# A change to a kernel

A Trainium2 kernel in raw Bass. Each change is traced through the code before it is run; then its result is given, and at the end why.

## The inputs

From the reference program:

~~~python
D_MODEL = 1024
BATCH = 1
SEQ = 1024
DEPTH = 1
DEC_BATCH = 1
DEC_SEQ = 64
PAST_LEN = 2048
CHUNK = 64
SB_HEADS = 16
SB_HEAD_DIM = 64
SB_WIDTH = SB_HEADS * SB_HEAD_DIM
SB_BLOCK = 128
GM_GROUPS = 8
GM_GROUP_DIM = 128
GM_WIDTH = GM_GROUPS * GM_GROUP_DIM
GM_CHUNK = 128
D_FF = 2816
CONV_WIDTH = 3
EPS = 1e-6
IN_WIDTH = 2 * GM_WIDTH + 3 * SB_WIDTH
kernel_name = "hybrid_stream_gmlp_stickbreak_convffn"
_drawn_inputs = setup_inputs
def setup_inputs(seed: int = 0) -> dict:
    key = jax.random.key(seed)
    ks = jax.random.split(key, 32)
    f32 = jnp.float32
    def nrm(k, shape, scale):
        return jax.random.normal(k, shape, f32) * scale
    def gain(k, shape):
        return 1.0 + 0.02 * jax.random.normal(k, shape, f32)
    L = DEPTH
    return {
        "x_prompt": nrm(ks[0], (BATCH, SEQ, D_MODEL), 1.0),
        "x_sample": nrm(ks[1], (DEC_BATCH, DEC_SEQ, D_MODEL), 1.0),
        "cache_sb_k": nrm(ks[2], (L, DEC_BATCH, PAST_LEN, SB_HEADS, SB_HEAD_DIM), 1.0),
        "cache_sb_v": nrm(ks[3], (L, DEC_BATCH, PAST_LEN, SB_HEADS, SB_HEAD_DIM), 1.0),
        "state_ffn_conv": nrm(ks[4], (L, DEC_BATCH, CONV_WIDTH - 1, 2 * D_FF), 1.0),
        "g_pre_mix": gain(ks[5], (L, D_MODEL)),
        "w_in": nrm(ks[6], (L, D_MODEL, IN_WIDTH), D_MODEL ** -0.5),
        "ln_v_g": gain(ks[7], (L, GM_WIDTH)),
        "ln_v_b": nrm(ks[8], (L, GM_WIDTH), 0.02),
        "w_s": nrm(ks[9], (L, GM_GROUPS, GM_CHUNK, GM_CHUNK), 0.5 * GM_CHUNK ** -0.5),
        "b_s": gain(ks[10], (L, GM_GROUPS, GM_CHUNK)),
        "w_gate": nrm(ks[11], (L, D_MODEL, 2 * D_MODEL), D_MODEL ** -0.5),
        "b_gate": nrm(ks[12], (L, 2 * D_MODEL), 0.01),
        "w_branch_a": nrm(ks[13], (L, GM_WIDTH, D_MODEL), GM_WIDTH ** -0.5),
        "w_branch_b": nrm(ks[14], (L, SB_WIDTH, D_MODEL), SB_WIDTH ** -0.5),
        "w_o": nrm(ks[15], (L, D_MODEL, D_MODEL), D_MODEL ** -0.5),
        "g_post_mix": gain(ks[16], (L, D_MODEL)),
        "g_pre_ffn": gain(ks[17], (L, D_MODEL)),
        "w_up": nrm(ks[18], (L, D_MODEL, 2 * D_FF), D_MODEL ** -0.5),
        "w_conv": nrm(ks[19], (L, CONV_WIDTH, 2 * D_FF), CONV_WIDTH ** -0.5),
        "b_conv": nrm(ks[20], (L, 2 * D_FF), 0.02),
        "w_down": nrm(ks[21], (L, D_FF, D_MODEL), D_FF ** -0.5),
        "g_post_ffn": gain(ks[22], (L, D_MODEL)),
    }
def setup_inputs(seed=0):
    import zlib
    import numpy as np
    out = dict(_drawn_inputs(seed))
    spreads = {}
    factors = {'ln_v_g': 22.955,
     'ln_v_b': 24.162,
     'b_s': 5.163,
     'b_gate': 8.0,
     'g_post_mix': 3.481,
     'g_pre_ffn': 2.776,
     'b_conv': 3.462,
     'g_post_ffn': 49.63,
     'cache_sb_k': 3.872}
    for name, (base, spread) in spreads.items():
        noise = np.random.default_rng([zlib.crc32(name.encode()), seed]).standard_normal(out[name].shape)
        drawn = base * np.exp(spread * noise) if base else spread * noise
        out[name] = __import__('jax').numpy.asarray(drawn.astype(out[name].dtype))
    for name, factor in factors.items():
        out[name] = (out[name] * factor).astype(out[name].dtype)
    return out
~~~

## The kernel

This version passes the check below. Parts that the changes do not touch are left out, as marked.

~~~python
from contextlib import ExitStack
import concourse.bass as bass
from concourse import mybir
from concourse.alu_op_type import AluOpType as ALU
ACT = mybir.ActivationFunctionType
F32 = mybir.dt.float32
F32R = mybir.dt.float32r
I32 = mybir.dt.int32
P = 128
D = 1024
KT = D // P
SEQ, DEC, PAST = 1024, 64, 2048
# ... lines 13 to 15 left out
FF = 2816
FT = FF // P
GAP = 2
COLS = GAP + SEQ + GAP + DEC
NCH = 3
CH = COLS // NCH
# ... lines 22 to 27 stand in the diff
def rows(m):
    return P if m < TILES - 1 else DEC
def col(m):
    return GAP + m * P if m < TILES - 1 else SCOL
class Place:
    def __init__(self, nc, start, size):
        self.nc, self.at, self.end = nc, start, start + size
    def __call__(self, name, shape, dtype=F32):
        size = 4
        for n in shape[1:]:
            size *= n
        t = self.nc.alloc_sbuf_tensor_at(name, shape, dtype, offset=self.at)
        self.at += (size + 31) // 32 * 32
        assert self.at <= self.end, (name, self.at - self.end)
        return t
class Sems:
    def __init__(self, nc, stack, phase):
        self.nc, self.phase, self.known = nc, phase, {}
        stack.callback(self.give_back)
# ... lines 47 to 49 left out
    def __call__(self, name):
        if name not in self.known:
            self.known[name] = self.nc.alloc_semaphore(f"{self.phase}_{name}")
        return self.known[name]
class Chain:
    def __init__(self, eng, sem, start=0):
        self.eng, self.sem, self.n = eng, sem, start
    def step(self, ins):
        self.n += 1
        ins.then_inc(self.sem, 1)
# ... lines 60 to 74 stand in the diff
    def split_one(self, pool, n, uses, slot, parity):
        pool.wait_ge(self.raw_ready[parity], (uses + 1) * 16)
        hold(pool, self.passed)
        self.nc.gpsimd.tensor_scalar(self.hi[:, slot, :], self.raw[:, parity, :], 1.0, 0.0,
                                     ALU.mult, ALU.add).then_inc(self.split, 1)
        pool.wait_ge(self.split, n * 2 + (self.CREDIT + 1))
        self.nc.gpsimd.tensor_tensor(self.lo[:, slot, :], self.raw[:, parity, :],
                                     self.hi[:, slot, :].bitcast(F32), ALU.subtract).then_inc(self.split, 1)
    def ready(self, pe, n):
        pe.wait_ge(self.split, n * 2 + (self.CREDIT + 2))
def hold(eng, passed):
    eng.sem_inc(passed)
def three_passes(nc, out, stat_hi, stat_lo, mov_hi, mov_lo, first, last):
    nc.tensor.matmul(out, stat_hi, mov_lo, start=first, stop=False)
# ... lines 89 to 106 left out
def build_layer(nc, a, o):
    base = (nc.sbuf_base + 63) // 64 * 64
    small = Place(nc, base, 3072)
    region = COLS * KT * 4 * 2
    r0 = base + 3072
    r1 = r0 + region
    rf = r1 + region
    f_size = nc.sbuf_usable_end - rf
    ident = small("ident", [P, P])
    par = small("par", [P, 512])
    def dram(name, shape):
        return nc.dram_tensor(name, shape, F32, kind="Internal").ap()
    u_dram = dram("u_scratch", (SEQ + DEC, D))
    q_dram = dram("q_scratch", (SEQ + DEC, D))
    ta_dram = dram("ta_scratch", (KT, P, COLS))
    gb_dram = dram("gb_scratch", (KT, P, COLS))
    x2_dram = dram("x2_scratch", (SEQ + DEC, D))
    def pair_of(name, start):
        pl = Place(nc, start, region)
        return pl(name + "_hi", [P, KT, COLS], F32R), pl(name + "_lo", [P, KT, COLS], F32R)
    hT = pair_of("hT", r0)
    yaT = pair_of("yaT", r1)
    ybT = pair_of("ybT", r0)
    mgT = pair_of("mergedT", r1)
    v_tok = nc.alloc_sbuf_tensor_at("v_tok", [P, TILES, D], F32, offset=rf)
    v_bytes = TILES * D * 4
    phase_project(nc, a, o, ident, par, hT, v_tok, u_dram, q_dram, r1, region, rf + v_bytes, f_size - v_bytes)
    phase_gating(nc, a, o, ident, par, v_tok, yaT, u_dram, rf + v_bytes, f_size - v_bytes)
    phase_gates(nc, a, par, hT, yaT, ta_dram, gb_dram, rf, f_size)
# ... lines 136 to 150 stand in the diff
        lnb = f("ln_b_row", [P, D])
        stage = f("stage", [P, 3, 512])
        ss = f("ss", [P, TILES])
        rstd = f("rstd", [P, TILES])
        tmp = f("rs_tmp", [P, TILES])
        stats = f("stats", [P, 2, 6])
        mv = f("mean_var", [P, TILES, 2])
        psA = ctx.enter_context(nc.psum_tensor("p1_psA", [P, 2, KT, P], F32))
        psB = ctx.enter_context(nc.psum_tensor("p1_psB", [P, 3, 512], F32))
        psP = ctx.enter_context(nc.psum_tensor("p1_psP", [P, 512], F32))
        x_tok = nc.alloc_sbuf_tensor_at("x_tok", [P, TILES, D], F32, offset=rf - TILES * D * 4)
        NM = 5
        NORM = 3
        with nc.Block() as block:
            @block.sync
            def _(sp):
                for m in range(TILES):
                    if m == NORM:
                        sp.dma_start(g_row[:, :], a["g_pre_mix"].to_broadcast([P, D])).then_inc(s("g_ready"), 16)
# ... lines 170 to 176 left out
            def _(pool):
                ring.start_pool(pool)
                nc.gpsimd.memset(ident[:], 0.0).then_inc(s("ident"), 1)
                pool.wait_ge(s("ident"), 1)
                nc.gpsimd.affine_select(out=ident[:], in_=ident[:], compare_op=ALU.not_equal, fill=1.0, base=0,
                                        pattern=[[-1, P]], channel_multiplier=1).then_inc(s("ident"), 1)
# ... lines 183 to 188 left out
            def _(pe):
                pe.sem_inc(s("proj_ready"), 2 * TILES)
                pe.wait_ge(s("ident"), 2)
# ... lines 192 to 206 left out
                with pe.Fori(0, NM) as i:
                    for c in range(2):
                        ring.ready(pe, i * 8 + 4 * c + 3)
                        for m in range(TILES):
                            n = c * TILES + m
                            pe.wait_ge(s("proj_free"), i * 2 * TILES + n + 1)
                            for k in range(KT):
                                slot, at = 4 * c + k // 2, (k % 2) * 512
# ... lines 215 to 220 left out
            def _(act):
                act.sem_inc(s("proj_free"), 3)
                for b in range(3):
                    act.sem_inc(s(f"stage_free{b}"), 16)
# ... lines 225 to 233 left out
                act.dma_start(lng[:, :], a["ln_v_g"].to_broadcast([P, D])).then_inc(s("ln_ready"), 16)
                act.dma_start(lnb[:, :], a["ln_v_b"].to_broadcast([P, D])).then_inc(s("ln_ready"), 16)
                act.wait_ge(s("ss_zero"), 1)
                def hi(m):
                    act.wait_ge(s("h_turned"), m + 1)
                    nc.scalar.activation(hT[0][:, :, col(m):col(m) + rows(m)], psA[:, m % 2, :, 0:rows(m)],
                                         ACT.Copy).then_inc(s("hT_hi"), 1)
# ... lines 241 to 283 left out
            def _(dve):
# ... lines 285 to 287 left out
                nc.vector.sem_inc(s("ss_zero"), 1)
                ch.step(clear_gaps(nc, nc.vector, *hT))
                def lo(m):
                    c = slice(col(m), col(m) + rows(m))
                    dve.wait_ge(s("hT_hi"), m + 1)
                    nc.vector.tensor_tensor(hT[1][:, :, c], psA[:, m % 2, :, 0:rows(m)], hT[0][:, :, c].bitcast(F32),
                                            ALU.subtract).then_inc(s("hT_lo"), 1)
                for m in range(TILES):
# ... lines 296 to 302 left out
                    nc.vector.scalar_tensor_tensor(out=x_tok[0:r, m, :], in0=x_tok[0:r, m, :], scalar=rstd[0:r, m:m + 1],
                                                   in1=g_row[0:r, :], op0=ALU.mult, op1=ALU.mult).then_inc(s("h_ready"), 1)
# ... lines 305 to 309 left out
                nc.vector.tensor_copy(par[:], psP[:]).then_inc(s("par_copied"), 1)
# ... lines 311 to 320 left out
                for m in range(TILES):
# ... lines 322 to 324 left out
                    nc.vector.scalar_tensor_tensor(out=v_tok[0:r, m, :], in0=v_tok[0:r, m, :], scalar=rstd[0:r, m:m + 1],
                                                   in1=lnb[0:r, :], op0=ALU.mult, op1=ALU.add).then_inc(s("v_normed"), 1)
def phase_gating(nc, a, o, ident, par, v_tok, yaT, u_dram, rf, rf_size):
    with ExitStack() as ctx:
# ... lines 329 to 336 left out
        with nc.Block() as block:
# ... lines 338 to 376 left out
            def _(act):
                act.wait_ge(s("ws_turned"), 1)
                nc.scalar.activation(wsT[:], psT[:, 0], ACT.Copy).then_inc(s("wsT_ready"), 1)
                for m in range(TILES):
                    act.wait_ge(s("ya_turned"), m + 1)
                    nc.scalar.activation(yaT[0][:, :, col(m):col(m) + rows(m)], psT[:, m % 2, :, 0:rows(m)],
                                         ACT.Copy).then_inc(s("yaT_hi"), 1)
            @block.vector
            def _(dve):
                clear_gaps(nc, nc.vector, *yaT).then_inc(s("gaps"), 1)
                def lo(m):
                    c = slice(col(m), col(m) + rows(m))
                    dve.wait_ge(s("yaT_hi"), m + 1)
                    nc.vector.tensor_tensor(yaT[1][:, :, c], psT[:, m % 2, :, 0:rows(m)], yaT[0][:, :, c].bitcast(F32),
                                            ALU.subtract).then_inc(s("yaT_lo"), 1)
                for m in range(TILES):
# ... lines 393 to 397 left out
                    nc.vector.tensor_tensor(ya[0:r, m % 2, :].rearrange("p (g c) -> p g c", g=GROUPS),
                                            psM[0:r, m % 2, :].rearrange("p (g c) -> p g c", g=GROUPS), bias,
                                            ALU.add).then_inc(s("biased"), 1)
                    dve.wait_ge(s("biased"), m + 1)
                    dve.wait_ge(s(f"u_ready{m % 2}"), 16 * (m // 2 + 1))
                    nc.vector.tensor_tensor(ya[0:r, m % 2, :], ya[0:r, m % 2, :], u[0:r, m % 2, :],
                                            ALU.mult).then_inc(s("ya_ready"), 1)
                    if m >= 1:
                        lo(m - 1)
                lo(TILES - 1)
def feature_product(nc, pe, out, ring, slot, act_pair):
    for ch in range(NCH):
        c = slice(ch * CH, (ch + 1) * CH)
        for k in range(KT):
            w = slice(k * P, (k + 1) * P)
            last = three_passes(nc, out[:, ch, 0:CH], ring.hi[:, slot, w], ring.lo[:, slot, w],
                                act_pair[0][:, k, c], act_pair[1][:, k, c], k == 0, k == KT - 1)
    return last
def by_chunks(t):
    return t.rearrange("p (n c) -> p n c", n=NCH)
def phase_gates(nc, a, par, hT, yaT, ta_dram, gb_dram, rf, rf_size):
    w_gate = a["w_gate"][0].rearrange("(k p) c -> p k c", p=P)
    w_a = a["w_branch_a"][0].rearrange("(k p) c -> p k c", p=P)
# ... lines 421 to 427 stand in the diff
        with nc.Block() as block:
            @block.sync
            def _(sp):
                with sp.Fori(0, KT // 2) as i:
                    for n in range(6):
                        kind, j = n % 3, i * 2 * P + (n // 3) * P
                        src = w_a[:, :, bass.ds(j, P)] if kind == 2 else w_gate[:, :, bass.ds(j + kind * D, P)]
                        ring.load(sp, i * 6 + n, n % 2, src, KT)
            @block.gpsimd
            def _(pool):
                ring.start_pool(pool)
                with pool.Fori(0, KT // 2) as i:
# ... lines 440 to 443 left out
            def _(pe):
                pe.sem_inc(s("product"), 6)
# ... lines 446 to 452 left out
            def _(act):
                act.sem_inc(s("ta_stored"), 16)
                act.sem_inc(s("gb_stored"), 16)
                with act.Fori(0, KT // 2) as i:
                    for u in range(2):
                        act.wait_ge(s("product"), i * 6 + (3 * u + 7))
                        act.wait_ge(s("ta_stored"), (i * 2 + (u + 1)) * 16)
                        nc.scalar.activation(by_chunks(ga[:, :]), ps[:, (3 * u) % 2, 0:NCH, 0:CH], ACT.Sigmoid,
                                             bias=par[:, bass.ds(i * 2 + (PAR["b_gate"] + u), 1)]).then_inc(s("gate"), 1)
                        act.wait_ge(s("product"), i * 6 + (3 * u + 8))
                        act.wait_ge(s("gb_stored"), (i * 2 + (u + 1)) * 16)
                        nc.scalar.activation(by_chunks(gb[:, :]), ps[:, (3 * u + 1) % 2, 0:NCH, 0:CH], ACT.Sigmoid,
                                             bias=par[:, bass.ds(i * 2 + (PAR["b_gate"] + KT + u), 1)]).then_inc(s("gate"), 1)
# ... lines 466 to 469 left out
                act.wait_ge(s("ta_stored"), 16 * (KT + 1))
                act.wait_ge(s("gb_stored"), 16 * (KT + 1))
            @block.vector
            def _(dve):
                dve.sem_inc(s("ps_free"), 2)
                with dve.Fori(0, KT // 2) as i:
                    for u in range(2):
                        dve.wait_ge(s("gate"), i * 4 + (2 * u + 1))
                        nc.vector.sem_inc(s("ps_free"), 1)
                        dve.wait_ge(s("gate"), i * 4 + (2 * u + 2))
                        nc.vector.sem_inc(s("ps_free"), 1)
                        dve.wait_ge(s("product"), i * 6 + (3 * u + 9))
                        nc.vector.tensor_tensor(by_chunks(ga[:, :]), ps[:, (3 * u + 2) % 2, 0:NCH, 0:CH],
                                                by_chunks(ga[:, :]), ALU.mult).then_inc(s("ta_ready"), 1)
                        dve.wait_ge(s("ta_ready"), i * 2 + (u + 1))
                        nc.vector.sem_inc(s("ps_free"), 1)
def phase_prompt_attention(nc, o, ident, ybT, q_dram, start, size):
    QT = SEQ // P
    STEPS = 2 * QT
    SCAN_LAG, WEIGH_LAG, TURN_LAG, AV_LAG = 1, 2, 3, 4
    ORDER = (0,1,3,5,7,6,4,2)
# ... lines 491 to 494 left out
    with ExitStack() as ctx:
# ... lines 496 to 533 left out
        with nc.Block() as block:
# ... lines 535 to 548 left out
            def _(pe):
# ... lines 550 to 557 left out
                def z(p, u):
                    i, par = ORDER[u % QT], u // QT
# ... lines 560 to 579 left out
                def av(p, u):
                    i, par = ORDER[u % QT], u // QT
                    g1 = groups_before(u + 1)
                    pe.wait_ge(s("aT_lo"), p * NG + (g1 + 2))
                    pe.wait_ge(s("v_split"), p * 4 + (2 * par + 2))
# ... lines 585 to 606 left out
                pe.sem_inc(s("av"), 2)
# ... lines 608 to 611 left out
            def _(act):
                def prep_hi(h, piece, par):
# ... lines 614 to 616 left out
                    nc.scalar.activation(dst, psP[:].rearrange("p t c -> p (t c)"), ACT.Copy).then_inc(s("prep_hi"), 1)
# ... lines 618 to 623 left out
                def split_hi(p, u):
# ... lines 625 to 627 left out
                    for g in range((i + 4) // 4):
                        n = min(4, i + 1 - 4 * g)
                        act.wait_ge(s("turned"), p * NG + (g0 + g + 1))
                        nc.scalar.activation(aT[:, u % 2, 4 * g:4 * g + n, 0, :], psT[:, (g0 + g) % 2, 0:n, :],
                                             ACT.Copy).then_inc(s("aT_hi"), 1)
                def y_low_rows(p, u):
                    act.wait_ge(s("av"), p * STEPS + (u + 3))
                    nc.scalar.activation(ytmp[:, u % 2, :], psY[64:128, 0:256], ACT.Copy).then_inc(s("y_low"), 1)
                def y_hi(p):
                    act.wait_ge(s("y"), (p + 1) * STEPS)
                    nc.scalar.activation(ybT[0][:, bass.ds(p, 1), GAP:GAP + SEQ].rearrange("p o c -> p (o c)"), yb[:, :],
                                         ACT.Copy).then_inc(s("yb_hi"), 1)
# ... lines 640 to 660 left out
                act.sem_inc(s("beta"), 2)
# ... lines 662 to 665 left out
            def _(pool):
                def split_v_hi(p, par, after):
# ... lines 668 to 671 left out
                    nc.gpsimd.tensor_scalar(v2[:, par, :, 0, :], raw_v[:, :, par * DH:(par + 1) * DH], 1.0, 0.0,
                                            ALU.mult, ALU.add).then_inc(s("v_split"), 1)
                def split_v_lo(h, par):
                    pool.wait_ge(s("v_split"), h * 2 + 1)
                    nc.gpsimd.tensor_tensor(v2[:, par, :, 1, :], raw_v[:, :, par * DH:(par + 1) * DH], v2[:, par, :, 0, :].bitcast(F32),
                                            ALU.subtract).then_inc(s("v_split"), 1)
# ... lines 678 to 687 left out
                def weigh(p, u):
# ... lines 689 to 691 left out
                    nc.gpsimd.tensor_tensor(wt[:, u % 8, 0:n - 1], wt[:, u % 8, 0:n - 1], rest[:, u % 2, 1:n],
                                            ALU.mult).then_inc(s("weights"), 1)
# ... lines 694 to 710 left out
                pool.sem_inc(s("weights"), 2)
# ... lines 712 to 715 left out
            def _(dve):
# ... lines 717 to 722 left out
                def prep_lo(h, piece, par):
# ... lines 724 to 727 left out
                    if which:
                        nc.vector.tensor_tensor(qT[64:128, par, c], flat[64:128, :], qT[64:128, par, c].bitcast(F32),
                                                ALU.subtract).then_inc(s("prep_lo"), 1)
# ... lines 731 to 748 left out
                def y_sum(p, u, wait_yb):
                    i, par = ORDER[u % QT], u // QT
# ... lines 751 to 793 left out
                dve.sem_inc(s("prep_lo"), 1)
                dve.sem_inc(s("scanned"), 4)
                dve.sem_inc(s("aT_lo"), 2)
                dve.sem_inc(s("y_first"), 1)
# ... lines 798 to 803 left out
def phase_sample_attention(nc, a, o, ident, ybT, q_dram, start, size):
# ... lines 805 to 815 left out
    with ExitStack() as ctx:
# ... lines 817 to 854 left out
        with nc.Block() as block:
            @block.sync
            def _(sp):
                def load(t, b, n):
                    c = bass.ds(t * P, P)
                    dst, sem = ((raw_k[:, b], f"raw_k{b}"), (raw_v, "raw_v"))[n]
                    past, new = caches[n]
                    sp.dma_start(dst[:, 0:TK - 1, :], past[:, :, c]).then_inc(s(sem), 16)
                    sp.dma_start(dst[0:DEC, TK - 1, :], new[:, c]).then_inc(s(sem), 16)
                    if not n:
                        sp.dma_start(raw_q[:, b, :], q_dram[SEQ:SEQ + DEC, c]).then_inc(s(sem), 16)
# ... lines 866 to 879 left out
            def _(pe):
                def bank_free(t, i):
                    before = [(t - 1, j) for j in range(len(ITEMS))] + [(t, j) for j in range(i)]
                    for at, j in reversed(before):
                        if j % BANKS == i % BANKS and has(at, ITEMS[j][0]) and (fixed(t) or i >= BANKS or ITEMS[j][0] == "K"):
                            kind, g = ITEMS[j]
                            pe.wait_ge(s(f"{kind}_lo"), count(at, kind, g) + (G if kind == "A" else 0))
# ... lines 887 to 907 left out
                def z(t, b, g):
# ... lines 909 to 914 left out
                    at = 0
# ... lines 916 to 946 left out
                pe.sem_inc(s("av"), 2)
                bodies(pe, step)
            @block.scalar
            def _(act):
# ... lines 951 to 978 left out
                def step(t, b):
# ... lines 980 to 986 left out
                    if has(t, "A"):
                        act.wait_ge(s("av"), t + 2)
                        nc.scalar.activation(ytmp[:], psY[:, P:2 * P], ACT.Copy).then_inc(s("y_low"), 1)
                        act.wait_ge(s("y_sum"), t * 2 + 2)
                        nc.scalar.activation(ybT[0][:, bass.ds(t - 1, 1), SCOL:COLS].rearrange("p o c -> p (o c)"), yb[:],
                                             ACT.Copy).then_inc(s("yb_hi"), 1)
                act.wait_ge(s("cleared"), 1)
                act.sem_inc(s("beta"), 2)
                bodies(act, step)
            @block.gpsimd
            def _(pool):
# ... lines 998 to 1012 left out
                pool.sem_inc(s("v_split"), 2)
# ... lines 1014 to 1031 left out
            def _(dve):
# ... lines 1033 to 1050 left out
                def scan(t, b):
# ... lines 1052 to 1054 left out
                    nc.vector.tensor_tensor(wt[:, b, new], wt[:, b, new], seen[:, 0, :], ALU.mult).then_inc(s("masked"), 1)
# ... lines 1056 to 1059 left out
                def weigh(t, b):
                    dve.wait_ge(s("masked"), t * 2 + 2)
                    dve.wait_ge(s("scanned"), t + 2)
                    nc.vector.tensor_tensor(wt[:, b, 0:KEYS - 1], wt[:, b, 0:KEYS - 1], rest[:, 1:KEYS],
                                            ALU.mult).then_inc(s("weights"), 1)
                def step(t, b):
# ... lines 1066 to 1073 left out
                    if has(t, "A"):
                        dve.wait_ge(s("y_low"), t)
                        for h in (slice(0, 64), slice(64, 128)):
                            nc.vector.tensor_tensor(yb[h, :], psY[h, h], ytmp[h, h], ALU.add).then_inc(s("y_sum"), 1)
                        dve.wait_ge(s("yb_hi"), t)
                        nc.vector.tensor_tensor(ybT[1][:, bass.ds(t - 1, 1), SCOL:COLS].rearrange("p o c -> p (o c)"), yb[:],
                                                ybT[0][:, bass.ds(t - 1, 1), SCOL:COLS].rearrange("p o c -> p (o c)").bitcast(F32),
                                                ALU.subtract).then_inc(s("yb_lo"), 1)
                dve.wait_ge(s("seen"), 6)
                dve.sem_inc(s("scanned"), 1)
                dve.sem_inc(s("weights"), 1)
                dve.sem_inc(s("A_lo"), G)
                dve.sem_inc(s("y_sum"), 2)
                nc.vector.memset(q_hi[:].bitcast(F32), 0.0)
                nc.vector.memset(q_lo[:].bitcast(F32), 0.0).then_inc(s("cleared"), 1)
                bodies(dve, step)
def phase_merge(nc, a, ybT, mgT, ta_dram, gb_dram, rf, rf_size):
    w_b = a["w_branch_b"][0].rearrange("(k p) c -> p k c", p=P)
# ... lines 1092 to 1098 stand in the diff
        U = 4
        with nc.Block() as block:
            @block.sync
            def _(sp):
                with sp.Fori(0, KT // U) as i:
                    for n in range(U):
                        ring.load(sp, i * U + n, n % 2, w_b[:, :, bass.ds(i * U * P + n * P, P)], KT)
            @block.gpsimd
            def _(pool):
                ring.start_pool(pool)
                with pool.Fori(0, KT // U) as i:
                    for n in range(U):
                        pool.wait_ge(s("product"), i * U + (n + 1))
                        ring.split_one(pool, i * U + n, i * 2 + n // 2, n, n % 2)
            @block.tensor
            def _(pe):
                pe.sem_inc(s("product"), U)
                with pe.Fori(0, KT // U) as i:
                    for n in range(U):
                        ring.ready(pe, i * U + n)
                        pe.wait_ge(s("gated"), i * U + (n + 1))
                        feature_product(nc, pe, ps[:, n % 2], ring, n, ybT).then_inc(s("product"), 1)
            @block.scalar
            def _(act):
                act.sem_inc(s("merged_hi"), 2)
                with act.Fori(0, KT // U) as i:
                    for n in range(U):
# ... lines 1126 to 1130 left out
                        nc.scalar.activation(mgT[0][:, bass.ds(j, 1), GAP:COLS].rearrange("p o c -> p (o c)"), ta[:, n % 2, GAP:COLS],
                                             ACT.Copy).then_inc(s("merged_hi"), 1)
            @block.vector
            def _(dve):
                dve.sem_inc(s("gated"), 2)
                dve.sem_inc(s("merged_lo"), 2)
                with dve.Fori(0, KT // U) as i:
                    for n in range(U):
# ... lines 1139 to 1142 left out
                        nc.vector.tensor_tensor(g, ps[:, n % 2, 0:NCH, 0:CH], g, ALU.mult).then_inc(s("gated"), 1)
                        dve.wait_ge(s("gated"), i * U + (n + 3))
                        dve.wait_ge(s(f"ta_ready{n % 2}"), (i * (U // 2) + (n // 2 + 1)) * 16)
                        nc.vector.tensor_tensor(ta[:, n % 2, :], ta[:, n % 2, :], gb[:, n % 2, :], ALU.add).then_inc(s("merged"), 1)
                        dve.wait_ge(s("merged"), i * U + (n + 1))
                        dve.wait_ge(s("merged_hi"), i * U + (n + 3))
# ... lines 1149 to 1172 stand in the diff
        ps = ctx.enter_context(nc.psum_tensor("p7_ps", [P, 2, D], F32))
        psT = ctx.enter_context(nc.psum_tensor("p7_psT", [P, 2, KT, P], F32))
        with nc.Block() as block:
            @block.sync
            def _(sp):
# ... lines 1178 to 1185 stand in the diff
                    if m >= 2:
                        sp.wait_ge(s("x2_ready"), m - 1)
                    src = a["x_prompt"][0, m * P:(m + 1) * P, :] if m < TILES - 1 else a["x_sample"][0]
# ... lines 1189 to 1194 stand in the diff
                pool.wait_ge(s("x2_stored0"), 16 * 5)
                pool.wait_ge(s("x2_stored1"), 16 * 4)
            @block.tensor
            def _(pe):
                def product(m):
                    for c in range(2):
                        if m >= 2 and c == 0:
                            pe.wait_ge(s("y_scaled"), m - 1)
                        for k in range(KT):
                            slot, at = 4 * c + k // 2, (k % 2) * 512
                            if m == 0 and k % 2 == 0:
                                pe.wait_ge(s("w_lo"), slot + 1)
                            last = three_passes(
                                nc, ps[0:rows(m), m % 2, c * 512:(c + 1) * 512], mgT[0][:, k, col(m):col(m) + rows(m)],
# ... lines 1209 to 1211 left out
                def turn(m):
# ... lines 1213 to 1215 left out
                    for k in range(KT):
                        last = nc.tensor.transpose(psT[:, m % 2, k, 0:rows(m)], h2[0:rows(m), m % 2, k * P:(k + 1) * P],
                                                   ident[0:rows(m), 0:rows(m)])
# ... lines 1219 to 1225 left out
            @block.scalar
            def _(act):
                def hi(m):
                    act.wait_ge(s("h2_turned"), m + 1)
                    nc.scalar.activation(h2T[0][:, :, col(m):col(m) + rows(m)], psT[:, m % 2, :, 0:rows(m)],
# ... lines 1231 to 1237 stand in the diff
                    act.wait_ge(s("product"), m + 1)
                    if m >= 2:
                        act.wait_ge(s("h2_ready"), m - 1)
                    nc.scalar.activation(junk[0:r, :], ps[0:r, m % 2, :], ACT.Square,
                                         accum_out=ss[0:r, m % 2, 0:1]).then_inc(s("squares"), 1)
                    act.wait_ge(s("squares"), 2 * m + 1)
                    if m >= LAG:
                        hi(m - LAG)
                    act.wait_ge(s("x2_ready"), m + 1)
                    nc.scalar.activation(junk[0:r, :], y[0:r, m % 2, :], ACT.Square,
                                         accum_out=ss[0:r, m % 2, 1:2]).then_inc(s("squares"), 1)
                    act.wait_ge(s("squares"), 2 * m + 2)
                for m in range(TILES - LAG, TILES):
                    hi(m)
            @block.vector
# ... lines 1253 to 1259 stand in the diff
                ch.step(clear_gaps(nc, nc.vector, *h2T))
                dve.wait_ge(s("g_ready"), 32)
                def lo(m):
                    c = slice(col(m), col(m) + rows(m))
                    dve.wait_ge(s("h2T_hi"), m + 1)
                    nc.vector.tensor_tensor(h2T[1][:, :, c], psT[:, m % 2, :, 0:rows(m)], h2T[0][:, :, c].bitcast(F32),
                                            ALU.subtract).then_inc(s("h2T_lo"), 1)
                for m in range(TILES):
                    r, b = rows(m), m % 2
                    dve.wait_ge(s("squares"), 2 * m + 1)
                    rsqrt_steps(nc, ch, ss[0:r, b, 0:1], rstd[0:r, b, 0:1], tmp[0:r, b, 0:1], 1.0 / D)
                    if m >= 2:
                        dve.wait_ge(s(f"x2_stored{b}"), 16 * (m // 2))
                    nc.vector.scalar_tensor_tensor(out=y[0:r, b, :], in0=ps[0:r, b, :], scalar=rstd[0:r, b, 0:1],
                                                   in1=g_post[0:r, :], op0=ALU.mult, op1=ALU.mult).then_inc(s("y_scaled"), 1)
                    dve.wait_ge(s("y_scaled"), m + 1)
                    dve.wait_ge(s(f"x_ready{b}"), 16 * (m // 2 + 1))
                    nc.vector.tensor_tensor(y[0:r, b, :], y[0:r, b, :], x[0:r, b, :], ALU.add).then_inc(s("x2_ready"), 1)
                    if m >= LAG:
                        lo(m - LAG)
                    dve.wait_ge(s("squares"), 2 * m + 2)
                    rsqrt_steps(nc, ch, ss[0:r, b, 1:2], rstd[0:r, b, 1:2], tmp[0:r, b, 1:2], 1.0 / D)
                    if m >= 2:
                        dve.wait_ge(s("h2_turned"), m - 1)
                    nc.vector.scalar_tensor_tensor(out=h2[0:r, b, :], in0=y[0:r, b, :], scalar=rstd[0:r, b, 1:2],
# ... lines 1285 to 1302 stand in the diff
        x = [r_("p8_up_gate", [P, COLS]), r_("p8_up_val", [P, COLS])]
        cv = [r_("p8_conv_gate", [P, COLS]), f_("p8_conv_val", [P, COLS])]
        tails = f_("p8_tails", [P, 4, 2 * FT])
        tail_rows = f_("p8_tail_rows", [2 * FT, 4, P])
        ss = r_("p8_ss", [P, TILES])
        rstd = r_("p8_rstd", [P, TILES])
        tmp = r_("p8_tmp", [P, TILES])
        r1 = r0 + r0_size
        x2 = nc.alloc_sbuf_tensor_at("p8_x2", [P, TILES, D], F32, offset=r1)
        g_row = nc.alloc_sbuf_tensor_at("p8_g_row", [P, D], F32, offset=r1 + TILES * D * 4)
        junk = nc.alloc_sbuf_tensor_at("p8_squares", [P, D], F32, offset=r1 + (TILES + 1) * D * 4)
        psU = ctx.enter_context(nc.psum_tensor("p8_psU", [P, BANKS, 512], F32))
        psD = ctx.enter_context(nc.psum_tensor("p8_psD", [P, BANKS, 512], F32))
        state = par[:, PAR["state0"]:PAR["state0"] + 4 * FT].rearrange("p (j t) -> p j t", j=2)
# ... lines 1317 to 1324 left out
                step(i * 2, 0, False)
                step(i * 2 + 1, 1, False)
            tail(FT - 1, 1)
        with nc.Block() as block:
# ... lines 1329 to 1338 stand in the diff
                    sp.dma_start(x2[0:rows(m), m, :], x2_dram[m * P:m * P + rows(m), :]).then_inc(s("x2_ready"), 16)
                sp.dma_start(g_row[:], a["g_post_ffn"].to_broadcast([P, D])).then_inc(s("x2_ready"), 16)
                sp.wait_ge(s("tail_rows"), 1)
                for j in range(4):
# ... lines 1343 to 1348 left out
                        sp.wait_ge(s("pool_added"), m - m // 3 + 1)
                    dst = o["y_prompt"][0, m * P:(m + 1) * P, :] if m < TILES - 1 else o["y_sample"][0]
                    sp.dma_start(dst, x2[0:rows(m), m, :]).then_inc(s("stored"), 16)
                sp.wait_ge(s("stored"), 16 * (TILES + 4))
# ... lines 1353 to 1366 stand in the diff
                        pool.wait_ge(s("scaled"), m + 1)
                        nc.gpsimd.tensor_tensor(x2[0:rows(m), m, :], x2[0:rows(m), m, :], acc[0:rows(m), m, :],
                                                ALU.add).then_inc(s("pool_added"), 1)
            @block.tensor
            def _(pe):
                def up(f, b):
                    for kind in range(2):
                        ring.ready(pe, f * 3 + kind)
                        slot = 3 * b + kind
                        for c in range(NCH):
                            pe.wait_ge(s("up_taken"), f * CHUNKS + (kind * NCH + c + 1))
                            cols = slice(c * CH, (c + 1) * CH)
                            for k in range(KT):
# ... lines 1380 to 1383 left out
                def down(f, b):
# ... lines 1385 to 1387 left out
                    for m in range(TILES):
                        r, c = rows(m), slice(col(m), col(m) + rows(m))
                        for h in range(2):
# ... lines 1391 to 1393 left out
                            three_passes(nc, psD[0:r, share_bank(b, n), :], hid_hi[:, c], hid_lo[:, c], ring.hi[:, slot, w],
                                         ring.lo[:, slot, w], True, True).then_inc(s("share"), 1)
# ... lines 1396 to 1399 left out
                pe.sem_inc(s("up"), 2 * CHUNKS)
                pe.sem_inc(s("share"), 2 * SHARES)
# ... lines 1402 to 1408 left out
            def _(act):
                def step(f, b, first):
                    for kind in range(2):
                        for c in range(NCH):
# ... lines 1413 to 1416 left out
                            nc.scalar.activation(x[kind][:, c * CH:(c + 1) * CH], psU[:, up_bank(b, kind, c), 0:CH],
                                                 ACT.Copy).then_inc(s("up_taken"), 1)
# ... lines 1419 to 1423 left out
                        at = kind * FT
                        nc.scalar.activation(cv[kind][:, GAP:COLS], x[kind][:, GAP:COLS], ACT.Identity,
                                             scale=par[:, bass.ds(f + (PAR["w_conv2"] + at), 1)],
                                             bias=par[:, bass.ds(f + (PAR["b_conv"] + at), 1)]).then_inc(s("conv_begun"), 1)
# ... lines 1428 to 1430 left out
                    nc.scalar.activation(hid_hi[:, GAP:COLS], cv[0][:, GAP:COLS], ACT.Copy).then_inc(s("hid_hi"), 1)
                act.sem_inc(s("up_taken"), BANKS)
                bodies(act, step, lambda f, b: None)
                act.wait_ge(s("tails_turned"), 1)
                nc.scalar.activation(tail_rows[:], psU[0:2 * FT, 0, :].rearrange("p (j c) -> p j c", j=4), ACT.Copy).then_inc(s("tail_rows"), 1)
# ... lines 1436 to 1441 left out
            def _(dve):
                def add_share(f, b):
                    for m in range(TILES):
                        for h in range(2):
# ... lines 1446 to 1448 left out
                            nc.vector.tensor_tensor(acc[0:r, m, w], psD[0:r, share_bank(b, n), :], acc[0:r, m, w],
                                                    ALU.add).then_inc(s("added"), 1)
                def convolve(f, kind):
                    at, xk, ck = kind * FT, x[kind], cv[kind]
                    dve.wait_ge(s("conv_begun"), f * 2 + (kind + 1))
                    nc.vector.tensor_copy(tails[:, 0:2, bass.ds(f + at, 1)], xk[:, GAP + SEQ - 2:GAP + SEQ].unsqueeze(2))
                    nc.vector.tensor_copy(tails[:, 2:4, bass.ds(f + at, 1)], xk[:, LAST - 2:LAST].unsqueeze(2)).then_inc(s("tails"), 1)
                    nc.vector.tensor_copy(xk[:, GAP + SEQ:SCOL].unsqueeze(2), state[:, :, bass.ds(f + at, 1)]).then_inc(s("history"), 1)
# ... lines 1457 to 1466 left out
                def step(f, b, first):
# ... lines 1468 to 1473 left out
                    nc.vector.tensor_tensor(cv[0][:, GAP:COLS], cv[0][:, GAP:COLS], cv[1][:, GAP:COLS], ALU.mult).then_inc(s("hid"), 1)
                    dve.wait_ge(s("hid_hi"), f + 1)
                    nc.vector.tensor_tensor(hid_lo[:, GAP:COLS], cv[0][:, GAP:COLS], hid_hi[:, GAP:COLS].bitcast(F32),
                                            ALU.subtract).then_inc(s("hid_lo"), 1)
                dve.sem_inc(s("conv"), 2)
                dve.sem_inc(s("hid"), 1)
                dve.sem_inc(s("hid_lo"), 1)
                dve.sem_inc(s("added"), BANKS)
# ... lines 1482 to 1489 left out
                for m in range(TILES):
                    r = rows(m)
                    nc.vector.scalar_tensor_tensor(out=acc[0:r, m, :], in0=acc[0:r, m, :], scalar=rstd[0:r, m:m + 1],
                                                   in1=g_row[0:r, :], op0=ALU.mult, op1=ALU.mult).then_inc(s("scaled"), 1)
                    if m % 3 == 2:
                        dve.wait_ge(s("scaled"), m + 1)
                        nc.vector.tensor_tensor(x2[0:r, m, :], x2[0:r, m, :], acc[0:r, m, :], ALU.add).then_inc(s("dve_added"), 1)
# ... lines 1497 to 1520 left out
~~~

## The check

Each version is built for the chip and then run in the instruction-level simulator with its race detector on. The run must end, and the outputs must be finite and agree with the reference within bounds. A version can fail by a data race, a semaphore race, a deadlock, NaN or inf, wrong values, a read of memory that it has not written, or a refusal by the build. The simulator fills memory that was never written with NaN and refuses most reads of bytes that still belong to an earlier tile.

## Change 1, to the kernel above

~~~diff
--- before.py
+++ after.py
@@ -22,6 +22,7 @@
 SCOL = GAP + SEQ + GAP
 TILES = SEQ // P + 1
 SLOT = 1024
+FFN_SLOTS = 6
 EPS = 1e-6
 SCALE = DH ** -0.5
 RSQRT_MAGIC = float(0x5F3759DF)
@@ -60,15 +61,21 @@
         self.eng.wait_ge(self.sem, self.n)
 class Weights:
     CREDIT = 4
-    def __init__(self, nc, s, phase, slots, raw_place, place):
-        self.nc, self.slots = nc, slots
-        self.raw = raw_place(f"{phase}_w_raw", [P, 2, SLOT])
-        self.hi = place(f"{phase}_w_hi", [P, slots, SLOT], F32R)
-        self.lo = place(f"{phase}_w_lo", [P, slots, SLOT], F32R)
+    AHEAD = 2
+    @staticmethod
+    def buffers(phase, slots, raw_place, place):
+        return (raw_place(f"{phase}_w_raw", [P, 2, SLOT]), place(f"{phase}_w_hi", [P, slots, SLOT], F32R),
+                place(f"{phase}_w_lo", [P, slots, SLOT], F32R))
+    def __init__(self, nc, s, buffers):
+        self.nc = nc
+        self.raw, self.hi, self.lo = buffers
         self.raw_ready = [s("raw_ready0"), s("raw_ready1")]
         self.split, self.passed = s("weights_split"), s("split_passed")
-    def start_pool(self, pool):
-        pool.sem_inc(self.split, self.CREDIT)
+    def start_pool(self, pool, ahead=0):
+        pool.sem_inc(self.split, self.CREDIT + 2 * ahead)
+    def start_ahead(self, sp):
+        for sem in self.raw_ready:
+            sp.sem_inc(sem, 16)
     def load(self, sp, n, parity, src, tiles):
         sp.wait_ge(self.split, n * 2 + 2)
         sp.dma_start(self.raw[:, parity, :].rearrange("p (k c) -> p k c", k=tiles), src).then_inc(self.raw_ready[parity], 16)
@@ -136,15 +143,17 @@
     phase_prompt_attention(nc, o, ident, ybT, q_dram, r1, region + f_size)
     phase_sample_attention(nc, a, o, ident, ybT, q_dram, r1, region + f_size)
     phase_merge(nc, a, ybT, mgT, ta_dram, gb_dram, rf, f_size)
-    phase_output(nc, a, ident, mgT, x2_dram, r0, region, rf, f_size)
-    phase_ffn(nc, a, o, ident, par, mgT, x2_dram, r0, region, rf, f_size)
+    ffn_place = Place(nc, rf, f_size)
+    ffn_ring = Weights.buffers("p8", FFN_SLOTS, ffn_place, ffn_place)
+    phase_output(nc, a, ident, mgT, x2_dram, ffn_ring, r0, region, rf, f_size)
+    phase_ffn(nc, a, o, ident, par, mgT, x2_dram, ffn_ring, ffn_place.at, r0, region, rf, f_size)
 def phase_project(nc, a, o, ident, par, hT, v_tok, u_dram, q_dram, r1, r1_size, rf, rf_size):
     w_in = a["w_in"][0].rearrange("(k p) c -> p k c", p=P)
     with ExitStack() as ctx:
         s = Sems(nc, ctx, "p1")
         f = Place(nc, rf, rf_size)
         ring_place = Place(nc, r1, r1_size)
-        ring = Weights(nc, s, "p1", 8, f, ring_place)
+        ring = Weights(nc, s, Weights.buffers("p1", 8, f, ring_place))
         par_rows = ring_place("par_rows", [P, 4, P])
         g_row = f("g_pre_row", [P, D])
         lng = f("ln_g_row", [P, D])
@@ -421,7 +430,7 @@
     with ExitStack() as ctx:
         s = Sems(nc, ctx, "p3")
         f = Place(nc, rf, rf_size)
-        ring = Weights(nc, s, "p3", 6, f, f)
+        ring = Weights(nc, s, Weights.buffers("p3", 6, f, f))
         ga = f("g_a", [P, COLS])
         gb = f("g_b", [P, COLS])
         ps = ctx.enter_context(nc.psum_tensor("p3_ps", [P, 2, 4, 512], F32))
@@ -1092,7 +1101,7 @@
     with ExitStack() as ctx:
         s = Sems(nc, ctx, "p6")
         f = Place(nc, rf, rf_size)
-        ring = Weights(nc, s, "p6", 4, f, f)
+        ring = Weights(nc, s, Weights.buffers("p6", 4, f, f))
         ta = f("p6_ta", [P, 2, COLS])
         gb = f("p6_gb", [P, 2, COLS])
         ps = ctx.enter_context(nc.psum_tensor("p6_ps", [P, 2, 4, 512], F32))
@@ -1149,24 +1158,31 @@
                         nc.vector.tensor_tensor(mgT[1][:, bass.ds(j, 1), GAP:COLS].rearrange("p o c -> p (o c)"), ta[:, n % 2, GAP:COLS],
                                                 mgT[0][:, bass.ds(j, 1), GAP:COLS].rearrange("p o c -> p (o c)").bitcast(F32),
                                                 ALU.subtract).then_inc(s("merged_lo"), 1)
-def phase_output(nc, a, ident, mgT, x2_dram, r0, r0_size, rf, rf_size):
+def phase_output(nc, a, ident, mgT, x2_dram, ffn_ring, r0, r0_size, rf, rf_size):
     w_o = a["w_o"][0].rearrange("(k p) c -> p k c", p=P)
+    w_up = a["w_up"][0].rearrange("(k p) c -> p k c", p=P)
     h2T = mgT
     RAW = 4
     LAG = 2
     with ExitStack() as ctx:
         s = Sems(nc, ctx, "p7")
-        f = Place(nc, rf, rf_size)
+        AHEAD, SLOT_BYTES = Weights.AHEAD, SLOT * 4
+        next_raw, next_hi, next_lo = ffn_ring
+        hi_at = rf + 2 * SLOT_BYTES
+        lo_at = hi_at + FFN_SLOTS * SLOT_BYTES
+        g = Place(nc, hi_at + AHEAD * SLOT_BYTES, (FFN_SLOTS - AHEAD) * SLOT_BYTES)
+        f = Place(nc, lo_at + AHEAD * SLOT_BYTES, rf + rf_size - lo_at - AHEAD * SLOT_BYTES)
         w = Place(nc, r0, r0_size)
         w_hi = w("p7_w_hi", [P, 8, SLOT], F32R)
         w_lo = w("p7_w_lo", [P, 8, SLOT], F32R)
         g_post = f("g_post_row", [P, D])
         g_ffn = f("g_ffn_row", [P, D])
-        x = f("p7_x", [P, 2, D])
+        x = g("p7_x", [P, 2, D])
         y = f("p7_y", [P, 2, D])
         h2 = f("p7_h2", [P, 2, D])
         junk = f("p7_squares", [P, D])
-        w_raw = f("p7_w_raw", [P, RAW, SLOT])
+        own_raw = g("p7_w_raw", [P, RAW - 2, SLOT])
+        w_raw = [next_raw[:, 0, :], next_raw[:, 1, :], own_raw[:, 0, :], own_raw[:, 1, :]]
         ss = f("p7_ss", [P, 2, 2])
         rstd = f("p7_rstd", [P, 2, 2])
         tmp = f("p7_tmp", [P, 2, 2])
@@ -1178,8 +1194,13 @@
                 for n in range(8):
                     if n >= RAW:
                         sp.wait_ge(s("w_lo"), n - RAW + 1)
-                    sp.dma_start(w_raw[:, n % RAW, :].rearrange("p (k c) -> p k c", k=2),
+                    sp.dma_start(w_raw[n % RAW].rearrange("p (k c) -> p k c", k=2),
                                  w_o[:, 2 * (n % 4):2 * (n % 4) + 2, (n // 4) * 512:(n // 4 + 1) * 512]).then_inc(s(f"raw_ready{n % RAW}"), 16)
+                for n in range(AHEAD):
+                    if n == 0:
+                        sp.wait_ge(s("w_lo"), RAW + AHEAD)
+                    sp.dma_start(next_raw[:, n, :].rearrange("p (k c) -> p k c", k=KT),
+                                 w_up[:, :, n * FF:n * FF + P]).then_inc(s(f"next_ready{n}"), 16)
                 sp.dma_start(g_post[:], a["g_post_mix"].to_broadcast([P, D])).then_inc(s("g_ready"), 16)
                 sp.dma_start(g_ffn[:], a["g_pre_ffn"].to_broadcast([P, D])).then_inc(s("g_ready"), 16)
                 for m in range(TILES):
@@ -1189,6 +1210,12 @@
                     sp.dma_start(x[0:rows(m), m % 2, :], src).then_inc(s(f"x_ready{m % 2}"), 16)
             @block.gpsimd
             def _(pool):
+                for n in range(AHEAD):
+                    pool.wait_ge(s(f"next_ready{n}"), 16)
+                    nc.gpsimd.tensor_scalar(next_hi[:, n, :], next_raw[:, n, :], 1.0, 0.0, ALU.mult, ALU.add).then_inc(s("next_split"), 1)
+                    pool.wait_ge(s("next_split"), 2 * n + 1)
+                    nc.gpsimd.tensor_tensor(next_lo[:, n, :], next_raw[:, n, :], next_hi[:, n, :].bitcast(F32),
+                                            ALU.subtract).then_inc(s("next_split"), 1)
                 for m in range(TILES):
                     pool.wait_ge(s("x2_ready"), m + 1)
                     pool.dma_start(x2_dram[m * P:m * P + rows(m), :], y[0:rows(m), m % 2, :]).then_inc(s(f"x2_stored{m % 2}"), 16)
@@ -1231,7 +1258,7 @@
                                          ACT.Copy).then_inc(s("h2T_hi"), 1)
                 for n in range(8):
                     act.wait_ge(s(f"raw_ready{n % RAW}"), 16 * (n // RAW + 1))
-                    nc.scalar.activation(w_hi[:, n, :], w_raw[:, n % RAW, :], ACT.Copy).then_inc(s("w_hi"), 1)
+                    nc.scalar.activation(w_hi[:, n, :], w_raw[n % RAW], ACT.Copy).then_inc(s("w_hi"), 1)
                 act.wait_ge(s("ss_set"), 1)
                 for m in range(TILES):
                     r = rows(m)
@@ -1253,7 +1280,7 @@
             def _(dve):
                 for n in range(8):
                     dve.wait_ge(s("w_hi"), n + 1)
-                    nc.vector.tensor_tensor(w_lo[:, n, :], w_raw[:, n % RAW, :], w_hi[:, n, :].bitcast(F32),
+                    nc.vector.tensor_tensor(w_lo[:, n, :], w_raw[n % RAW], w_hi[:, n, :].bitcast(F32),
                                             ALU.subtract).then_inc(s("w_lo"), 1)
                 ch = Chain(dve, s("dve_chain"))
                 nc.vector.memset(ss[:], 1.0).then_inc(s("ss_set"), 1)
@@ -1285,18 +1312,19 @@
                                                    in1=g_ffn[0:r, :], op0=ALU.mult, op1=ALU.mult).then_inc(s("h2_ready"), 1)
                 for m in range(TILES - LAG, TILES):
                     lo(m)
-def phase_ffn(nc, a, o, ident, par, h2T, x2_dram, r0, r0_size, rf, rf_size):
+def phase_ffn(nc, a, o, ident, par, h2T, x2_dram, ffn_ring, ffn_ring_end, r0, r0_size, rf, rf_size):
     w_up = a["w_up"][0].rearrange("(k p) c -> p k c", p=P)
     w_down = a["w_down"][0].rearrange("(f p) c -> f p c", p=P)
     SHARES = 2 * TILES
     CHUNKS = 2 * NCH
     BANKS = 4
     LAST = SCOL + DEC
+    AHEAD = Weights.AHEAD
     with ExitStack() as ctx:
         s = Sems(nc, ctx, "p8")
-        f_ = Place(nc, rf, rf_size)
+        f_ = Place(nc, ffn_ring_end, rf + rf_size - ffn_ring_end)
         r_ = Place(nc, r0, r0_size)
-        ring = Weights(nc, s, "p8", 6, f_, f_)
+        ring = Weights(nc, s, ffn_ring)
         acc = r_("p8_acc", [P, TILES, D])
         hid_hi = r_("p8_hid_hi", [P, COLS], F32R)
         hid_lo = r_("p8_hid_lo", [P, COLS], F32R)
@@ -1329,10 +1357,11 @@
             @block.sync
             def _(sp):
                 def step(f, b, first):
-                    for kind in range(3):
+                    for kind in range(AHEAD if first else 0, 3):
                         src = (w_up[:, :, bass.ds(f * P + kind * FF, P)] if kind < 2
                                else w_down[bass.ds(f, 1), :, :].rearrange("o p (k c) -> (o p) k c", k=KT))
                         ring.load(sp, f * 3 + kind, (3 * b + kind) % 2, src, KT)
+                ring.start_ahead(sp)
                 bodies(sp, step, lambda f, b: None)
                 sp.wait_ge(s("up"), CHUNKS * (FT + 2))
                 for m in range(TILES):
@@ -1353,14 +1382,14 @@
             @block.gpsimd
             def _(pool):
                 def step(f, b, first):
-                    for kind in range(3):
+                    for kind in range(AHEAD if first else 0, 3):
                         if kind < 2:
                             pool.wait_ge(s("up"), f * CHUNKS + (kind + 1) * NCH)
                         else:
                             pool.wait_ge(s("share"), f * SHARES + SHARES)
                         n = 3 * b + kind
                         ring.split_one(pool, f * 3 + kind, (f - b) * 3 // 2 + n // 2, n, n % 2)
-                ring.start_pool(pool)
+                ring.start_pool(pool, AHEAD)
                 bodies(pool, step, lambda f, b: None)
                 for m in range(TILES):
                     if m % 3 != 2:
~~~

### Trace

1. Hunks in order.
- `FFN_SLOTS = 6`.
- `Weights`: `AHEAD = 2`; allocation moves to `buffers`; `start_pool` adds `2 * ahead` to `weights_split`; `start_ahead` adds 16 to `raw_ready0` and `raw_ready1`.
- `build_layer`: the p8 ring is allocated at `rf` before `phase_output`.
- p1, p3, p6: same allocations through `buffers`.
- `phase_output` placement: `g` lies in ring hi slots 2..5 (`x`, `own_raw`), `f` starts at lo slot 2; `w_raw` becomes a list over `next_raw` and `own_raw`.
- p7 sync: `w_o` loads go to `w_raw[n % RAW]`; two new `w_up` loads into `next_raw`, one wait on `w_lo`, semaphores `next_ready0/1`.
- p7 gpsimd: splits into `next_hi`, `next_lo` slots 0 and 1, semaphore `next_split`.
- p7 act and dve: read `w_raw[n % RAW]`.
- `phase_ffn`: `f_` starts at `ffn_ring_end`; the first body skips kinds 0 and 1 on sync and pool; credits from `start_ahead` and `start_pool(pool, AHEAD)`.

2. p1, p3, p6: `buffers` allocates raw, hi, lo in the old order from the same places, and `ahead=0` leaves the credit at 4. Nothing moves.

3. Space in p7. `SLOT_BYTES` = 4096. Raw takes rf..rf+8192, `hi_at` = rf+8192, `lo_at` = rf+32768, the ring ends at rf+57344. `g` covers rf+16384..rf+32768, 16384 bytes; `x` takes 8192 and `own_raw` 8192, an exact fit for `self.at <= self.end`. `f` starts at rf+40960. It holds `g_post` 4096, `g_ffn` 4096, `y` 8192, `h2` 8192, `junk` 4096 and three tiles of 32 bytes: 28768 bytes, ending at rf+69728.
Does that fit `f_size`? `region` = 1092·8·4·2 = 69888, so `rf` = base+3072+139776 = base+142848. The Trainium skill, "SBUF — State Buffer", gives 224 KiB active with 16 KiB reserved for descriptor scratch, so about 212992 bytes usable; `f_size` is near 70144. The passing p8 uses 57344 + 4368 (`p8_conv_val`) + 704 (`tails`) + 2048 (`tail_rows`) = 64464, which is only a lower bound. 69728 against 70144 leaves 416 bytes. The exact `nc.sbuf_base` and `nc.sbuf_usable_end` are not printed; on the skill's figure it fits.

4. The `w_o` loads and their readers. For n = 0..7 the buffer is `w_raw[n % 4]`: n = 0, 4 use `next_raw[:, 0]`; n = 1, 5 use `next_raw[:, 1]`; n = 2, 6 and 3, 7 use `own_raw`. The reload wait `w_lo >= n - RAW + 1` gives 1, 2, 3, 4 for n = 4..7, each the dve subtract of the previous tenant, and that subtract follows `w_hi >= n + 1`, so the act copy is also done. These reloads are ordered.

5. The new loads. Is `next_raw[:, n]` free when the `w_up` slice lands? The last readers of `next_raw[:, 0]` are act copy and dve subtract n = 4, complete at `w_lo` = 5. The last readers of `next_raw[:, 1]` are those of n = 5, complete at `w_lo` = 6. The only wait is `sp.wait_ge(s("w_lo"), RAW + AHEAD)` = 6, placed before n = 0. The Trainium skill, "DMA: Bandwidth & Descriptors", states that semaphore waits happen on the issuing sequencer before dispatch, so the n = 1 load is also issued after that wait. `w_lo` counts single increments from dve subtracts in order, each preceded by `w_hi >= n + 1`; 6 covers n = 0..5 on both engines, and through `raw_ready{n % RAW}` the `w_o` DMAs that wrote there. One wait at 6 covers both buffers.

6. Can that wait hang? All eight `w_o` loads are issued before it. Act's copy loop and dve's subtract loop stand first in their streams and need only `raw_ready*` and `w_hi`. `g_post`, `g_ffn` and `x` loads come later on sync, and dve waits for `g_ready` only after its eight subtracts. `w_lo` reaches 6 without any later sync instruction.

7. The source and shapes. `w_up[:, :, n * FF:n * FF + P]` is [128, 8, 128], matching the rearrange with `k=KT` over 1024. It equals `bass.ds(f * P + kind * FF, P)` at f = 0, kind = n. Parity `(3 * b + kind) % 2` and slot `3 * b + kind` at b = 0 give 0 and 1, which match `next_raw[:, n]`, `next_hi[:, n]`, `next_lo[:, n]`.

8. The p7 pool splits. n = 0: `next_ready0 >= 16`, hi written (`next_split` 1), wait 1, lo written (2). n = 1: `next_ready1 >= 16`, hi (3), wait `2 * 1 + 1` = 3, lo (4). Each lo reads its own hi behind the wait. Each `next_ready` has one DMA. All operands are SBUF, legal on GpSimd, with F32R outputs of the form in `split_one`. Bytes written are rf+8192..16384 and rf+32768..40960, which neither `g` nor `f` covers. Nobody waits for `next_split` = 4 inside p7; p8's matmuls rely on the block's end, whose mechanism is not printed and on which every phase handover of SBUF data in the printed code rests. The splits delay the `x2_dram` stores only until the new loads land, and step 6 shows those are issued.

9. p8 counts on `weights_split`. `start_pool(pool, 2)` gives 8, the value the old code had after splits 0 and 1 (4 + 2·2). `ring.ready` for n = 0 waits 6, n = 1 waits 8: both met by the credit. `ring.load` n = 2 waits 6, met; raw parity 0 was last read in p7. `split_one` n = 2 increments to 9, waits 2·2+5 = 9, then 10; `ready` n = 2 waits 10. Load n = 3 waits 8, n = 4 waits 10. Last: n = 65 waits 135 internally and ends at 136 = 8 + 2·64. All values agree with the old sequence from n = 2 on.

10. p8 counts on `raw_ready`. `start_ahead` sets both to 16. Split n = 2 has `uses` = 0 + 2//2 = 1 and waits 32: credit plus load n = 2. For f = 1, b = 1: kind 0 has local n = 3, `uses` = 1, parity 1, wait 32: credit plus load 3. Kind 1 has local n = 4, `uses` = 2, wait 48: credit, load 2, load 4. For f = 2, b = 0: `uses` = 3, wait 64 on parity 0 after loads 2, 4, 6. Could a wait be met by different increments? The credit is a sequencer increment issued on sync before any load, and no wait for 16 remains. Load 4 waits `split >= 10`, after split 2 passed its wait for 32. Each wait value is reached by one set of increments.

11. `first`. The printed loop lines call `step(..., False)`; the calls with `True` are left out. The values match only if `first` is true for f = 0 alone. `split_passed` gets two fewer increments; no printed line waits on it.

12. Aliasing into p8. Hi slots 2..5 and lo slots 2..5 held `x`, `own_raw` and the `f` tiles `g_post`, `g_ffn` and `y`; `split_one` rewrites each slot before `ring.ready` lets the matmuls read it. `f_` starts at rf+57344 as before. Raw slots are written by DMA under the ring's own name before each read, in p7 too.

13. Weighing. No certain fault was found. The riskiest new access is the `w_up` load into `next_raw[:, 1]`, closed by `sp.wait_ge(s("w_lo"), RAW + AHEAD)`. Residual risks are the 416-byte margin of step 3 and the unprinted `first` calls of step 11. The forecast is a pass.

Verdict before the run: it passes the check (chance of passing: 77 in 100).

### Result

The version passed the check.

## Why change 1 passed

A near version read memory that it had not written, or went out of bounds:

~~~text
RuntimeError: Attempt to read data for sbuf tensor p8_w_hi_9695 (id: 91) accessed memory that's potentially conflicting with
  - p7_next_hi_8398 (line 1169, 
~~~

From that version to this one (the hunks that bear on the fault; 5 others are left out):

~~~diff
--- before.py
+++ after.py
@@ -63,9 +63,11 @@
     CREDIT = 4
     AHEAD = 2
-    def __init__(self, nc, s, phase, slots, raw_place, place):
-        self.nc, self.slots = nc, slots
-        self.raw = raw_place(f"{phase}_w_raw", [P, 2, SLOT])
-        self.hi = place(f"{phase}_w_hi", [P, slots, SLOT], F32R)
-        self.lo = place(f"{phase}_w_lo", [P, slots, SLOT], F32R)
+    @staticmethod
+    def buffers(phase, slots, raw_place, place):
+        return (raw_place(f"{phase}_w_raw", [P, 2, SLOT]), place(f"{phase}_w_hi", [P, slots, SLOT], F32R),
+                place(f"{phase}_w_lo", [P, slots, SLOT], F32R))
+    def __init__(self, nc, s, buffers):
+        self.nc = nc
+        self.raw, self.hi, self.lo = buffers
         self.raw_ready = [s("raw_ready0"), s("raw_ready1")]
         self.split, self.passed = s("weights_split"), s("split_passed")
@@ -142,6 +144,8 @@
     phase_sample_attention(nc, a, o, ident, ybT, q_dram, r1, region + f_size)
     phase_merge(nc, a, ybT, mgT, ta_dram, gb_dram, rf, f_size)
-    phase_output(nc, a, ident, mgT, x2_dram, r0, region, rf, f_size)
-    phase_ffn(nc, a, o, ident, par, mgT, x2_dram, r0, region, rf, f_size)
+    ffn_place = Place(nc, rf, f_size)
+    ffn_ring = Weights.buffers("p8", FFN_SLOTS, ffn_place, ffn_place)
+    phase_output(nc, a, ident, mgT, x2_dram, ffn_ring, r0, region, rf, f_size)
+    phase_ffn(nc, a, o, ident, par, mgT, x2_dram, ffn_ring, ffn_place.at, r0, region, rf, f_size)
 def phase_project(nc, a, o, ident, par, hT, v_tok, u_dram, q_dram, r1, r1_size, rf, rf_size):
     w_in = a["w_in"][0].rearrange("(k p) c -> p k c", p=P)
@@ -1164,13 +1168,9 @@
         s = Sems(nc, ctx, "p7")
         AHEAD, SLOT_BYTES = Weights.AHEAD, SLOT * 4
-        raw_end = rf + 2 * SLOT_BYTES
-        lo_at = raw_end + FFN_SLOTS * SLOT_BYTES
-        next_raw = nc.alloc_sbuf_tensor_at("p7_next_raw", [P, 2, SLOT], F32, offset=rf)
-        next_hi = nc.alloc_sbuf_tensor_at("p7_next_hi", [P, AHEAD, SLOT], F32R, offset=raw_end)
-        next_lo = nc.alloc_sbuf_tensor_at("p7_next_lo", [P, AHEAD, SLOT], F32R, offset=lo_at)
-        first_free = raw_end + AHEAD * SLOT_BYTES
-        g = Place(nc, first_free, lo_at - first_free)
-        first_free = lo_at + AHEAD * SLOT_BYTES
-        f = Place(nc, first_free, rf + rf_size - first_free)
+        next_raw, next_hi, next_lo = ffn_ring
+        hi_at = rf + 2 * SLOT_BYTES
+        lo_at = hi_at + FFN_SLOTS * SLOT_BYTES
+        g = Place(nc, hi_at + AHEAD * SLOT_BYTES, (FFN_SLOTS - AHEAD) * SLOT_BYTES)
+        f = Place(nc, lo_at + AHEAD * SLOT_BYTES, rf + rf_size - lo_at - AHEAD * SLOT_BYTES)
         w = Place(nc, r0, r0_size)
         w_hi = w("p7_w_hi", [P, 8, SLOT], F32R)
@@ -1323,7 +1323,7 @@
     with ExitStack() as ctx:
         s = Sems(nc, ctx, "p8")
-        f_ = Place(nc, rf, rf_size)
+        f_ = Place(nc, ffn_ring_end, rf + rf_size - ffn_ring_end)
         r_ = Place(nc, r0, r0_size)
-        ring = Weights(nc, s, "p8", FFN_SLOTS, f_, f_)
+        ring = Weights(nc, s, ffn_ring)
         acc = r_("p8_acc", [P, TILES, D])
         hid_hi = r_("p8_hid_hi", [P, COLS], F32R)
~~~

The weak place is the handover of hi and lo slots 0 and 1. GpSimd writes them in `phase_output`. `phase_ffn` skips those two splits with `range(AHEAD if first else 0, 3)`, so its first matmuls read them without any write in that phase.

The rule comes from the check and the message: the simulator refuses most reads of bytes that still belong to an earlier tile. Ownership goes by tensor, not by address.

The near version wrote through `nc.alloc_sbuf_tensor_at("p7_next_hi", ...)` at rf+8192 and read through a second tensor made by `Weights(nc, s, "p8", FFN_SLOTS, f_, f_)` at the same bytes. The message names this pair: `p8_w_hi_9695` against `p7_next_hi_8398`.

The passing version allocates once, `ffn_ring = Weights.buffers("p8", FFN_SLOTS, ffn_place, ffn_place)`. `phase_output` takes `next_raw, next_hi, next_lo = ffn_ring` and `phase_ffn` takes `Weights(nc, s, ffn_ring)`, so writer and reader use one tensor. Slots 2..5 still lie under `g` and `f` tiles, but `split_one` rewrites each before `ring.ready` admits a read.

Both versions place these slots at the same addresses, so the near fault is likely one of the checker's bookkeeping (not run on a chip). The simulator pass settles nothing about the chip.

The trace in hindsight. Steps 7, 8 and 12 carried the pass, but no step states that `next_hi` and `ring.hi` are one tensor; step 12 checks the name only for the raw slots. Step 13 ranked another access as riskiest, though its closing wait on `w_lo` at 6 is right.

Step 3 is false in "= 64464": `Place` rounds 4368 up to 4384, giving 64480. Step 12 is loose in "as before": the old `f_ = Place(nc, rf, rf_size)` began at rf, and only its tiles after the ring began at rf+57344.

Step 3 rested on the unprinted `nc.sbuf_base` and `nc.sbuf_usable_end`, step 8 on the unprinted block end, step 11 on the left-out `first` calls. The result settles that 69728 bytes fit, and that the handover and the `first` calls hold in the simulator.

To carry over. When a change moves a write into an earlier phase and drops it from the later one, check that writer and reader use the same tensor handle: the simulator refuses most reads through a second allocation at the same offset when nothing has been written through that allocation first.
